# A change to a kernel

A Trainium2 kernel in raw Bass. Each change is traced through the code before it is run; then its result is given, and at the end why.

## The inputs

From the reference program:

~~~python
D_MODEL = 1024
BATCH = 1
SEQ = 256
DEPTH = 2
NORM_EPS = 1e-6
GLA_HEADS = 4
GLA_DV = D_MODEL // 8
GLA_DK = GLA_DV // 2
GLA_LOWRANK = 16
GLA_TAU = 16.0
GLA_CHUNK = 64
NSA_HEADS = 8
NSA_KV_GROUPS = 2
NSA_HEAD_DIM = D_MODEL // 16
CMP_BLOCK = 32
CMP_STRIDE = 16
CMP_HIDDEN = 4 * NSA_HEAD_DIM
SEL_BLOCK = 64
N_SELECT = 8
WINDOW = 512
Q_BLOCK = 128
D_INNER = 2 * D_MODEL
SSM_HEAD_DIM = 64
SSM_HEADS = D_INNER // SSM_HEAD_DIM
SSM_GROUPS = 4
SSM_STATE = 128
CONV_K = 4
SSM_CHUNK = 64
CONV_CH = D_INNER + 2 * SSM_GROUPS * SSM_STATE
FFN_DENSE = ((8 * D_MODEL // 3 + 127) // 128) * 128
N_EXPERTS = 8
TOP_K = 2
FFN_EXPERT = 7 * D_MODEL // 2
N_EVEN = (DEPTH + 1) // 2
N_ODD = DEPTH // 2
HYB_SPLITS = (GLA_HEADS * GLA_DK, GLA_HEADS * GLA_DK, GLA_HEADS * GLA_DV, GLA_LOWRANK, GLA_HEADS * GLA_DV,
              NSA_HEADS * NSA_HEAD_DIM, 6 * NSA_KV_GROUPS * NSA_HEAD_DIM, 3 * NSA_HEADS)
HYB_IN = sum(HYB_SPLITS)
SSM_SPLITS = (D_INNER, CONV_CH, SSM_HEADS)
def setup_inputs(seed=0):
    out = dict(first_inputs(seed))
    for name, value in second_inputs(seed + 1).items():
        if name != "x":
            out[name + "_2"] = value
    return out
def setup_inputs(seed=0):
    import zlib
    import numpy as np
    out = dict(_drawn_inputs(seed))
    spreads = {}
    factors = {'gla_gk_bias': 5.297,
     'nsa_cmp_pe': 4.675,
     'ssm_conv_b': 4.262,
     'ssm_d': 2.986,
     'pre_norm_gain_2': 2.835,
     'post_norm_gain_2': 3.711,
     'b_ada_2': 2.973}
    for name, (base, spread) in spreads.items():
        noise = np.random.default_rng([zlib.crc32(name.encode()), seed]).standard_normal(out[name].shape)
        drawn = base * np.exp(spread * noise) if base else spread * noise
        out[name] = __import__('jax').numpy.asarray(drawn.astype(out[name].dtype))
    for name, factor in factors.items():
        out[name] = (out[name] * factor).astype(out[name].dtype)
    return out
~~~

## The kernel

This version passes the check below. Parts that the changes do not touch are left out, as marked.

~~~python
import math
import numpy as np
import concourse.bass as bass
from concourse import mybir
from contextlib import ExitStack
F32 = mybir.dt.float32
I32 = mybir.dt.int32
ALU = mybir.AluOpType
ACT = mybir.ActivationFunctionType
AX = mybir.AxisListType
D = 1024
T = 256
NT = 2
KD = 8
EPS = 1e-6
NEG = -1e30
SLOT = 4096
RING = 4
DENSE_TILES = 22
EXPERT_TILES = 28
N_EXP = 8
CAP = 96
HYB_ITEMS = (512, 512, 512, 512, 512, 296)
SSM_BLOCKS = 10
INV_2PI = 1.0 / (2.0 * math.pi)
MAGIC = 12582912.0
PI_PARTS = (6.28125, 1.93500518798828125e-3, 3.01991598e-7, 1.1e-14)
def const_layout():
    widths = [
        ("ident", 128), ("triu", 128), ("glam", 128), ("scanm", 256), ("dist", 512),
        ("cmpb", 240), ("cmpm", 240), ("dil", 512), ("caus", 512), ("iota", 8), ("freq", 8),
        ("ones", 128), ("striu", 128), ("iotac", CAP),
    ]
    at, out = 0, {}
    for name, width in widths:
        out[name] = (at, width)
        at += width
    return out, at
def param_layout():
    widths = [("c", 8), ("c2", 8)]
    widths += [(f"b{i}", 24) for i in range(6)] + [(f"n{i}", 8) for i in range(6)]
    widths += [("post0", 8), ("post1", 8), ("fnorm", 8), ("glan", 1), ("gkb", 2), ("convw", 96), ("convb", 24), ("gnorm", 16), ("pe", 32)]
    at, out = 0, {}
    for name, width in widths:
        out[name] = (at, width)
        at += width
    return out, at
def units(tiles):
    return [(f, min(4, tiles - f)) for f in range(0, tiles, 4)]
class Program:
    NAMES = ("tensor", "vector", "scalar", "gpsimd", "sync")
    def __init__(self, nc, ctx, sems):
        self.nc, self.ctx, self.sems = nc, ctx, sems
        self.marks = {}
        self.queue = {n: [] for n in self.NAMES}
        self.sem = {n: self.semaphore(f"s_{n}") for n in self.NAMES[:4]}
        self.count = {n: 0 for n in self.NAMES[:4]}
    def semaphore(self, name):
        if name not in self.sems:
            self.sems[name] = self.ctx.enter_context(self.nc.semaphore(name))
        return self.sems[name]
    def enter_branch(self, flag):
        self.fence()
        self.outer = (self.queue, self.sem, self.count, flag)
        self.queue = {n: [] for n in self.NAMES}
        self.sem = {n: self.semaphore(f"b_{n}") for n in self.NAMES[:4]}
        self.count = {n: 0 for n in self.NAMES[:4]}
    def leave_branch(self):
        self.fence()
        inner = self.queue
        self.queue, self.sem, self.count, flag = self.outer
        for n in self.NAMES:
            self.queue[n].append(([], (flag, inner[n]), "branch"))
    def put(self, name, build, waits, signal=True):
        if signal:
            self.count[name] += 1
        self.queue[name].append((flat(waits), build, (self.sem[name], 1) if signal else None))
        return (self.sem[name], self.count[name])
    def pe(self, build, *waits, signal=True):
        return self.put("tensor", build, waits, signal)
    def dve(self, build, *waits):
        return self.put("vector", build, waits)
    def act(self, build, *waits):
        return self.put("scalar", build, waits)
    def pool(self, build, *waits):
        return self.put("gpsimd", build, waits)
    def dma(self, name, channel, out, in_, *waits):
        channel[1] += 16
        self.queue[name].append((flat(waits), lambda e: e.dma_start(out, in_), (channel[0], 16)))
        return (channel[0], channel[1])
    def channel(self, name):
        return [self.semaphore(name), 0]
    def fence(self):
        marks = [(self.sem[n], self.count[n]) for n in self.NAMES[:4]]
        for n in self.NAMES[:4]:
            self.queue[n].append((flat(marks), None, None))
        return marks
    def emit(self):
        with self.nc.Block() as block:
            for name in self.NAMES:
                self.emit_engine(block, name)
    def emit_engine(self, block, name):
        def walk(eng, steps):
            seen = {}
            for waits, build, update in steps:
                for s, v in waits:
                    if v > seen.get(s.name, 0):
                        eng.wait_ge(s, v)
                        seen[s.name] = v
                if update == "branch":
                    flag, inner = build
                    value = eng.value_load(flag, min_val=0, max_val=2 * T)
                    with eng.If(value > 0):
                        walk(eng, inner)
                elif build is not None:
                    ins = build(eng)
                    if update is not None:
                        ins.then_inc(*update)
        {"tensor": block.tensor, "vector": block.vector, "scalar": block.scalar,
         "gpsimd": block.gpsimd, "sync": block.sync}[name](lambda eng: walk(eng, self.queue[name]))
def flat(waits):
    out = []
    for w in waits:
        if w is None:
            continue
        if isinstance(w, list):
            out += flat(w)
        else:
            out.append(w)
    return out
class Slots:
    def __init__(self, bufs):
        self.bufs, self.last, self.at = bufs, [[] for _ in bufs], 0
    def take(self):
        i = self.at % len(self.bufs)
        self.at += 1
        return i, self.bufs[i], self.last[i]
    def give(self, i, *tokens):
        self.last[i] = list(tokens)
class Ring:
    def __init__(self, P, slots, order):
        self.P, self.slots, self.order = P, slots, order
        self.asked, self.ready = [], {}
        if order is not None:
            self.chan = [P.channel(f"s_w{i}") for i in range(len(slots))]
            for n in range(len(slots)):
                self.load(n, None)
    def load(self, n, after):
        if self.order is None or n >= len(self.order):
            return
        i = n % len(self.slots)
        src, width = self.order[n]
        self.ready[n] = self.P.dma("sync", self.chan[i], self.slots[i][:, 0:width], src, after)
    def next(self, src, width=SLOT):
        n = len(self.asked)
        self.asked.append((src, width))
        return n, self.slots[n % len(self.slots)], self.ready.get(n)
    def done(self, n, *tokens):
        self.load(n + len(self.slots), list(tokens))
class Reload:
    def __init__(self, P, slots, tag):
        self.P, self.slots, self.n = P, slots, 0
        self.chan = [P.channel(f"s_r{i}") for i in range(len(slots))]
        base = tag
        for i, c in enumerate(self.chan):
            c[1] = P.marks.get((base, i), 0)
        self.free = [None for _ in slots]
        self.tag = tag
    def next(self, src, width=SLOT):
        i = self.n % len(self.slots)
        self.n += 1
        ready = self.P.dma("sync", self.chan[i], self.slots[i][:, 0:width], src, self.free[i])
        self.P.marks[self.tag + 1, i] = self.chan[i][1]
        return i, self.slots[i], ready
    def done(self, i, *tokens):
        self.free[i] = list(tokens)
def pipeline(n, stages, lag):
    for i in range(n + lag * (len(stages) - 1)):
        for s, stage in enumerate(stages):
            if 0 <= i - lag * s < n:
                stage(i - lag * s)
def model(nc, d, out):
    with ExitStack() as ctx:
        build_model(nc, d, out, ctx)
def build_model(nc, d, out, ctx):
    CL, CW = const_layout()
    PL, PW = param_layout()
    def sb(name, shape, dt=F32):
        return ctx.enter_context(nc.sbuf_tensor(name, shape, dt))
    cst = sb("cst", [128, CW])
    par = sb("par", [128, PW])
    small = sb("small", [128, 672])
    X = sb("X", [128, NT, D])
    hT = sb("hT", [128, KD, T])
    macc = sb("macc", [128, 3 * D])
    mods = sb("mods", [128, 6, 24])
    gate_bc = sb("gate_bc", [128, D])
    aT = sb("aT", [128, 2, 4, T])
    sil = sb("sil", [128, 2, T])
    st = sb("st", [128, 64])
    postok = sb("postok", [128, 2], I32)
    ring_mem = [sb(f"ring{i}", [128, SLOT]) for i in range(RING)]
    ARENA = 19500
    arena = sb("arena", [128, ARENA])
    banks = [ctx.enter_context(nc.psum_tensor(f"ps{i}", [128, 512], F32)) for i in range(8)]
    d_dtw = sb("dtw", [128, 8, 32])
    cs = sb("cs", [128, 4, 16])
    flag = sb("flag", [128, 1], I32)
    sems = {}
    def schedule(order):
        P = Program(nc, ctx, sems)
        def C(name):
            a, w = CL[name]
            return cst[:, a:a + w]
        def V(name):
            a, w = PL[name]
            return par[:, a:a + w]
        ident, triu, ones = C("ident"), C("triu"), C("ones")
        class Arena:
            def __init__(self):
                self.at = 0
            def reset(self):
                self.at = 0
            def get(self, *shape):
                n = int(np.prod(shape))
                assert self.at + n <= ARENA, (self.at, n)
                ap = arena[:, self.at:self.at + n]
                self.at += n
                if len(shape) == 2:
                    ap = ap.rearrange("p (a b) -> p a b", b=shape[1])
                elif len(shape) == 3:
                    ap = ap.rearrange("p (a b c) -> p a b c", b=shape[1], c=shape[2])
                return ap
        AR = Arena()
        first = P.channel("s_first")
        for dst, src in ((cst[:, :], d["cst"]), (par[:, :], d["par"]), (small[:, :], d["small"]),
                         (X[:, :, :], d["x"].rearrange("(t p) n -> p t n", p=128)),
                         (postok[:, :], d["pos"]), (d_dtw[:, :, :], d["dtw"])):
            tok = P.dma("sync", first, dst, src)
        loaded = tok
        ring = Ring(P, ring_mem, order)
        P.queue["tensor"].append((flat([loaded]), None, None))
        P.queue["vector"].append((flat([loaded]), None, None))
        P.queue["scalar"].append((flat([loaded]), None, None))
        P.queue["gpsimd"].append((flat([loaded]), None, None))
        cmp2 = small[:, 0:256].rearrange("p (j h n) -> p j h n", j=2, h=2)
        gkup = small[0:16, 256:512]
        rows32 = small[:, 512:608].rearrange("p (a n) -> p a n", a=3)
        PB = Slots(banks)
        class Hold:
            def __init__(self, n):
                self.n = n
                self.bufs = PB.bufs[-n:]
                self.last = PB.last[-n:]
                PB.bufs, PB.last = PB.bufs[:-n], PB.last[:-n]
            def back(self):
                PB.bufs = PB.bufs + self.bufs
                PB.last = PB.last + self.last
        def copy_on(which, out_, in_, *waits):
            if which == 0:
                return P.dve(lambda e: e.tensor_copy(out_, in_), *waits)
            return P.act(lambda e: e.activation(out_, in_, ACT.Copy), *waits)
        def tt(out_, a, b, op, *waits):
            return P.dve(lambda e: e.tensor_tensor(out_, a, b, op), *waits)
        def stt(out_, a, s, b, op0, op1, *waits):
            return P.dve(lambda e: e.scalar_tensor_tensor(out=out_, in0=a, scalar=s, in1=b, op0=op0, op1=op1), *waits)
        def ts(out_, a, s1, s2, op0, op1, *waits):
            if op1 is None:
                return P.dve(lambda e: e.tensor_scalar(out_, a, s1, None, op0), *waits)
            return P.dve(lambda e: e.tensor_scalar(out_, a, s1, s2, op0, op1), *waits)
        def recip(out_, a, *waits):
            return P.dve(lambda e: e.reciprocal(out_, a), *waits)
        def actf(out_, in_, f, *waits, bias=0.0, scale=1.0, accum=None):
            if accum is None:
                return P.act(lambda e: e.activation(out_, in_, f, bias=bias, scale=scale), *waits)
            return P.act(lambda e: e.activation(out_, in_, f, bias=bias, scale=scale, accum_out=accum), *waits)
        def mm(out_, a, b, start, stop, *waits, signal=False):
            return P.pe(lambda e: e.matmul(out_, a, b, start=start, stop=stop, skip_group_check=True),
                        *waits, signal=signal)
        def tr(out_, in_, n, *waits):
            return P.pe(lambda e: e.transpose(out_, in_, ident[0:n, 0:n]), *waits)
        def rsqrt(y, v, t0, *waits):
            a = actf(t0, v, ACT.Ln, *waits)
            a = actf(y, t0, ACT.Exp, a, scale=-0.5)
            b = tt(t0, y, v, ALU.mult, a)
            b = tt(t0, t0, y, ALU.mult, b)
            b = ts(t0, t0, -0.5, 1.5, ALU.mult, ALU.add, b)
            return tt(y, y, t0, ALU.mult, b)
        ex = st[:, 0:16]
        sc = st[:, 16:32]
        cc = par[:, 0:16]
        t = actf(ex, cc, ACT.Exp, scale=-1.0)
        t = ts(ex, ex, 1.0, None, ALU.add, None, t)
        t = recip(ex, ex, t)
        t_sc = tt(sc, cc, ex, ALU.mult, t)
        macc_free = [t_sc]
        mod_tok = {}
        def adaln_steps(i):
            col = 16 + (8 if i >= 4 else 0)
            prev = [None]
            def step(k):
                n, w, ready = ring.next(d["mod"][i][k * 128:(k + 1) * 128, :], 3 * D)
                s = st[:, col + k:col + k + 1]
                wv = w[:, 0:3 * D]
                if k == 0:
                    tok = ts(macc[:, :], wv, s, None, ALU.mult, None, ready, list(macc_free))
                else:
                    tok = stt(macc[:, :], wv, s, macc[:, :], ALU.mult, ALU.add, ready, prev[0])
                prev[0] = tok
                ring.done(n, tok)
            def last():
                bi, bank, free = PB.take()
                for j in range(24):
                    tok = mm(bank[:, j:j + 1], macc[:, j * 128:(j + 1) * 128], ones[:, 0:1], True, True,
                             prev[0], free, signal=(j == 23))
                macc_free[:] = [tok]
                m = mods[:, i, :]
                t1 = tt(m, bank[:, 0:24], V(f"b{i}"), ALU.add, tok)
                PB.give(bi, t1)
                t2 = stt(m[:, 8:16], m[:, 8:16], 1.0, V(f"n{i}"), ALU.add, ALU.mult, t1)
                if i >= 4:
                    t1 = tt(m[:, 16:24], m[:, 16:24], V(f"post{i - 4}"), ALU.mult, t1)
                mod_tok[i] = [t1, t2]
            return [lambda k=k: step(k) for k in range(KD)] + [last]
        background = [step for i in range(6) for step in adaln_steps(i)]
        left = list(background)
        def bg(n=1):
            for _ in range(n):
                if left:
                    left.pop(0)()
        def need_mod(i):
            while i not in mod_tok:
                bg()
        def row_bc(dst, cols, n, *waits):
            toks = []
            for c in range(0, n, 4):
                m = min(4, n - c)
                bi, bank, free = PB.take()
                for j in range(m):
                    tok = mm(bank[:, j * 128:(j + 1) * 128], cols[:, c + j:c + j + 1].broadcast_to([128, 128]), ident, True, True,
                             free, *waits, signal=(j == m - 1))
                toks.append(copy_on(1, dst[:, c * 128:(c + m) * 128], bank[:, 0:m * 128], tok))
                PB.give(bi, toks[-1])
            return toks
# ... lines 345 to 371 left out
        def start_phase():
            P.fence()
            AR.reset()
        def feat(w, n, c, bank_ap, m, *waits):
            wv = w[:, 0:8 * n].rearrange("p (k n) -> p k n", k=8)
            for k in range(KD):
                tok = mm(bank_ap, wv[:, k, c:c + m], hT[:, k, :], k == 0, k == 7, *waits, signal=(k == 7))
            return tok
        def tokm(w, n, c, m, t, bank_ap, *waits):
            wv = w[:, 0:8 * n].rearrange("p (k n) -> p k n", k=8)
            for k in range(KD):
                tok = mm(bank_ap, hT[:, k, t * 128:(t + 1) * 128], wv[:, k, c:c + m], k == 0, k == 7, *waits, signal=(k == 7))
            return tok
        def silu_(dst, src, tmp, *waits):
            return actf(dst, src, ACT.Silu, *waits)
        def turn(src, dst, n, *waits, scale=None):
            ends = []
            for k in range(0, n, 2):
                bi, bank, free = PB.take()
                for j in range(2):
                    for t in range(NT):
                        p = tr(bank[:, j * 256 + t * 128:j * 256 + (t + 1) * 128],
                               src[:, t, (k + j) * 128:(k + j + 1) * 128], 128, free, *waits)
                o_, i_ = dst[:, k:k + 2, :], bank[:, :].rearrange("p (a b) -> p a b", a=2)
                if scale is None:
# ... lines 397 to 402 left out
        def out_proj(mT, tiles, src, *waits):
            n_items = tiles // 4
            H = Hold(4)
            for it in range(n_items):
                n, w, ready = ring.next(src[it, :, :])
                wv = w[:, :].rearrange("p (k n) -> p k n", k=4)
                for kk in range(4):
# ... lines 410 to 417 left out
        def add_gated(i, H, tok, tmp):
            gt = row_bc(gate_bc[:, :], mods[:, i, 16:24], 8)
            for t in range(NT):
                for c in range(2):
                    s = slice(c * 512, (c + 1) * 512)
                    a = tt(tmp[:, 2 * t + c, :], H.bufs[2 * t + c][:, :], gate_bc[:, s], ALU.mult, tok, gt)
                    tt(X[:, t, s], X[:, t, s], tmp[:, 2 * t + c, :], ALU.add, a)
                    H.last[2 * t + c] = [a]
            H.back()
        def attend(branches, pairs, finish):
# ... lines 428 to 433 left out
            H = Hold(2)
# ... lines 435 to 490 left out
        def hybrid():
# ... lines 492 to 507 left out
            def hyb_next(m):
                at = off[0]
                off[0] += 8 * m
                bg()
                return ring.next(d["hyb_w_in"][:, at:at + 8 * m], 8 * m)
# ... lines 513 to 567 left out
            S = AR.get(2, 128)
# ... lines 569 to 673 left out
            for j in range(2):
                src = kc2 if j == 0 else vc2
                n, w, ready = ring.next(d["cmp_w1"][j, :, :])
                wv = w[:, :].rearrange("p (m n) -> p m n", m=16)
                bi, bank, free = PB.take()
                for hh in range(2):
                    for m in range(16):
                        rhs = src[:, :, 2 * m:2 * m + 16 * 14 + 1:16]
                        mm(bank[:, hh * 32:hh * 32 + 30], wv[:, m, hh * 128:(hh + 1) * 128], rhs, m == 0, m == 15, ready, free)
                    for m in range(16):
# ... lines 684 to 755 left out
            def hp_(h):
                return slice(64 * (h // 4), 64 * (h // 4) + 64)
# ... lines 758 to 764 left out
            def finish(b, t, bank, sums, toks):
                r = recip(sums, sums, toks)
                r = tt(sums, sums, gb[:, t, 1 + b:24:3], ALU.mult, r)
                a = tt(tmpo[t], bank[:, :].rearrange("p (h n) -> p h n", h=8), sums.unsqueeze(2).broadcast_to([128, 8, 64]),
                       ALU.mult, r, otok[t])
                otok[t] = tt(ob[t], ob[t], tmpo[t], ALU.add, a, ob_tok[t])
                ob_tok[t] = otok[t]
                return [a]
# ... lines 773 to 782 left out
        def ffn(gu, down_, tiles, after_h, load=None):
            load = load or ring
            us = units(tiles)
            H = Hold(4)
            aslots = Slots([aT[:, i, :, :] for i in range(2)])
            sslots = Slots([sil[:, i, :] for i in range(2)])
            state = {}
            def up(u):
                f, nt = us[u]
                ai, ab, afree = aslots.take()
                ends = []
                for it in range(nt // 2):
                    n, w, ready = load.next(gu[f // 2 + it, :, :])
                    for q in range(2):
                        bi, bank, free = PB.take()
                        feat(w, 512, q * 128, bank[:, 0:256], 128, ready, free, after_h)
                        p = feat(w, 512, 256 + q * 128, bank[:, 256:512], 128)
                        si, sl, sfree = sslots.take()
                        a = actf(sl, bank[:, 0:256], ACT.Silu, p, sfree)
                        m = tt(ab[:, 2 * it + q, :], sl, bank[:, 256:512], ALU.mult, a, afree)
                        sslots.give(si, m)
                        PB.give(bi, m)
                        ends.append(m)
                    load.done(n, p)
                state[u] = (ai, ab, ends)
            def down(u):
                if load is ring:
                    bg(3)
                f, nt = us[u]
                ai, ab, ends = state.pop(u)
                n, w, ready = load.next(down_[u * 128:(u + 1) * 128, 0:nt * D], nt * D)
                wv = w[:, :].rearrange("p (k n) -> p k n", k=4)
                for kk in range(nt):
                    k = f + kk
                    for t in range(NT):
                        for c in range(2):
                            tok = mm(H.bufs[2 * t + c][:, :], ab[:, kk, t * 128:(t + 1) * 128], wv[:, kk, c * 512:(c + 1) * 512],
                                     k == 0, k == tiles - 1, ready, ends, H.last[2 * t + c],
                                     signal=(kk == nt - 1 and t == 1 and c == 1))
                load.done(n, tok)
                aslots.give(ai, tok)
                return tok
            up(0)
            for u in range(len(us)):
                if u + 1 < len(us):
                    up(u + 1)
                tok = down(u)
            return H, tok
        def dense():
            start_phase()
            h = norm_mod(1)
            H, tok = ffn(d["dense_gu"], d["dense_down"], DENSE_TILES, h)
            add_gated(1, H, tok, AR.get(4, 512))
        def moe():
# ... lines 837 to 863 left out
                b = P.dve(lambda e, l=l: e.max_index(i8, m8, l), a, prev)
                b = P.dve(lambda e: e.tensor_copy(f8, i8), b)
                c = tt(wk[:, 0:1], m8[:, 1:2], m8[:, 0:1], ALU.subtract, a, prev)
                c = actf(wk[:, 1:2], wk[:, 0:1], ACT.Exp, c)
                c = ts(wk[:, 2:3], wk[:, 1:2], 1.0, None, ALU.add, None, c)
                c = recip(wk[:, 3:4], wk[:, 2:3], c)
                c = tt(wk[:, 4:5], wk[:, 1:2], wk[:, 3:4], ALU.mult, c)
                g, sl = gt[:, t, :], sel[:, t, :]
                x1 = ts(oh, C("iota"), f8[:, 1:2], None, ALU.is_equal, None, b, prev)
                x2 = ts(sl, C("iota"), f8[:, 0:1], None, ALU.is_equal, None, b)
                x3 = ts(g, sl, wk[:, 3:4], None, ALU.mult, None, x2, c)
                x3 = stt(g, oh, wk[:, 4:5], g, ALU.mult, ALU.add, x1, x3)
                x2 = tt(sl, sl, oh, ALU.add, x3)
                prev = [x2]
                gates.append(x2)
            bi, bank, free = PB.take()
            mm(bank[:, 0:8], C("striu"), sel[:, 0, :], True, True, gates, free)
            mm(bank[:, 8:16], C("striu"), sel[:, 1, :], True, False)
            p = mm(bank[:, 8:16], ones, sel[:, 0, :], False, True, signal=True)
            pf, sf, of = (v.rearrange("p t n -> p (t n)") for v in (posm, sel, over))
            a = stt(pf, bank[:, 0:16], 1.0, sf, ALU.add, ALU.mult, p)
            PB.give(bi, a)
            pos_tok = ts(pf, pf, -1.0, None, ALU.add, None, a)
            a = ts(of, pf, float(CAP), None, ALU.is_ge, None, pos_tok)
            r = P.dve(lambda e: e.tensor_reduce(wk[:, 5:6], of, AX.X, ALU.add), a, prev)
            a = tt(of, of, gt.rearrange("p t n -> p (t n)"), ALU.mult, r)
            bi, bank, free = PB.take()
            p = mm(bank[:, 0:1], ones, wk[:, 5:6], True, True, r, free, signal=True)
            fl = P.dve(lambda e: e.tensor_copy(flag[:, :], bank[:, 0:1]), p)
            PB.give(bi, fl)
            disp = Slots([AR.get(NT, CAP) for _ in range(2)])
            comb = Slots([AR.get(NT, CAP) for _ in range(2)])
            combT = Slots([AR.get(NT, 128) for _ in range(2)])
            hgs = Slots([AR.get(KD, CAP) for _ in range(2)])
            aslots = Slots([aT[:, i, :, 0:CAP] for i in range(2)])
            sslots = Slots([AR.get(2 * CAP) for _ in range(3)])
            ysT = AR.get(8, CAP)
            ysb = AR.get(D)
            state = {}
            acc_tok = [[zero, zero], [zero, zero]]
            ys_free = [None, None]
            us = units(EXPERT_TILES)
            def gather(e_):
                di, dm, dfree = disp.take()
                a = [ts(dm[:, t, :], C("iotac"), posm[:, t, e_:e_ + 1], None, ALU.is_equal, None, pos_tok, dfree) for t in range(NT)]
                ci, cm, cfree = comb.take()
                b = [ts(cm[:, t, :], C("iotac"), posm[:, t, e_:e_ + 1], gt[:, t, e_:e_ + 1], ALU.is_equal, ALU.mult,
                        pos_tok, cfree) for t in range(NT)]
                hi, hg, hfree = hgs.take()
                ends = []
                for q in range(2):
                    bi, bank, free = PB.take()
                    for j in range(4):
                        k = 4 * q + j
                        for t in range(NT):
                            p = mm(bank[:, j * CAP:(j + 1) * CAP], xn[:, t, k * 128:(k + 1) * 128], dm[:, t, :], t == 0, t == 1,
                                   a, free, h, signal=(j == 3 and t == 1))
                    es = [actf(hg[:, 4 * q + j, :], bank[:, j * CAP:(j + 1) * CAP], ACT.Identity, p, hfree,
                               bias=mods[:, 3, 4 * q + j:4 * q + j + 1], scale=mods[:, 3, 8 + 4 * q + j:9 + 4 * q + j])
                          for j in range(4)]
                    PB.give(bi, *es)
                    ends += es
                disp.give(di, p)
                bi, bank, free = PB.take()
                for t in range(NT):
                    p = tr(bank[0:CAP, t * 128:(t + 1) * 128], cm[:, t, :], 128, b, free)
                comb.give(ci, p)
                ti, ct, tfree = combT.take()
                c = copy_on(1, ct[0:CAP, :, :], bank[0:CAP, 0:256].rearrange("p (t n) -> p t n", t=2), p, tfree)
                PB.give(bi, c)
                state[e_] = (hi, hg, ends, ti, ct, c)
            def up(e_, u):
                f, nt = us[u]
                hi, hg, hend = state[e_][0:3]
                ai, ab, afree = aslots.take()
                ends = []
                for it in range(nt // 2):
                    n, w, ready = ring.next(d["moe_gu"][e_ * 14 + f // 2 + it, :, :])
                    wv = w[:, :].rearrange("p (k n) -> p k n", k=8)
                    bi, bank, free = PB.take()
                    for q in range(4):
                        for k in range(KD):
                            p = mm(bank[:, q * CAP:(q + 1) * CAP], wv[:, k, q * 128:(q + 1) * 128], hg[:, k, :], k == 0, k == 7,
                                   ready, free, hend, signal=(q == 3 and k == 7))
                    ring.done(n, p)
                    si, sl, sfree = sslots.take()
                    a = actf(sl, bank[:, 0:2 * CAP], ACT.Silu, p, sfree)
                    m = tt(ab[:, 2 * it:2 * it + 2, :], sl.rearrange("p (a n) -> p a n", a=2),
                           bank[:, 2 * CAP:4 * CAP].rearrange("p (a n) -> p a n", a=2), ALU.mult, a, afree)
                    sslots.give(si, m)
                    PB.give(bi, m)
                    ends.append(m)
                if u == len(us) - 1:
                    hgs.give(hi, p)
                state[e_, u] = (ai, ab, ends)
            H = Hold(2)
            def down(e_, u):
                f, nt = us[u]
                ai, ab, ends = state.pop((e_, u))
                n, w, ready = ring.next(d["moe_down"][(e_ * 7 + u) * 128:(e_ * 7 + u + 1) * 128, :])
                wv = w[:, :].rearrange("p (k n) -> p k n", k=4)
                for kk in range(nt):
                    for dt in range(8):
                        y = H.bufs[dt // 4][:, (dt % 4) * CAP:(dt % 4 + 1) * CAP]
                        tok = mm(y, wv[:, kk, dt * 128:(dt + 1) * 128], ab[:, kk, :], f + kk == 0 and dt % 4 == 0,
                                 f + kk == EXPERT_TILES - 1 and dt % 4 == 3, ready, ends, H.last[0], H.last[1],
                                 signal=(kk == nt - 1 and dt == 7))
                ring.done(n, tok)
                aslots.give(ai, tok)
                if u == len(us) - 1:
                    cs_ = []
                    for q in range(2):
                        c = copy_on(q, ysT[:, 4 * q:4 * q + 4, :], H.bufs[q][:, 0:4 * CAP].rearrange("p (a n) -> p a n", a=4),
                                    tok, ys_free[0])
                        H.last[q] = [c]
                        cs_.append(c)
                    state[e_, "y"] = cs_
            def scatter(e_):
                cs_ = state.pop((e_, "y"))
                ti, ct, c = state.pop(e_)[3:6]
                es = []
                for q in range(2):
                    bi, bank, free = PB.take()
                    for j in range(4):
                        p = tr(bank[0:CAP, j * 128:(j + 1) * 128], ysT[:, 4 * q + j, :], 128, cs_, free)
                    es.append(copy_on(q, ysb[0:CAP, q * 512:(q + 1) * 512], bank[0:CAP, :], p, ys_free[1]))
                    PB.give(bi, es[-1])
                ys_free[0] = p
                for t in range(NT):
                    for cc in range(2):
                        s = slice(cc * 512, (cc + 1) * 512)
                        bi, bank, free = PB.take()
                        p = mm(bank[:, :], ct[0:CAP, t, :], ysb[0:CAP, s], True, True, es, c, free, signal=True)
                        a = tt(acc[:, t, s], acc[:, t, s], bank[:, :], ALU.add, p, acc_tok[t][cc])
                        acc_tok[t][cc] = a
                        PB.give(bi, a)
                combT.give(ti, p)
                ys_free[1] = p
            steps = [(e_, u) for e_ in range(N_EXP) for u in range(len(us))]
            gather(0)
            up(0, 0)
            for i, (e_, u) in enumerate(steps):
                if i + 1 < len(steps):
                    up(*steps[i + 1])
                if u == 4 and e_ + 1 < N_EXP:
                    gather(e_ + 1)
                if u == 0 and e_ > 0:
                    scatter(e_ - 1)
                down(e_, u)
            scatter(N_EXP - 1)
            H.back()
            P.enter_branch(flag[0:1, 0:1])
            PB.last = [[] for _ in PB.last]
            own = [arena[:, ARENA - (i + 1) * SLOT:ARENA - i * SLOT] for i in range(2)]
            assert AR.at <= ARENA - 2 * SLOT
            last = {(t, c): None for t in range(NT) for c in range(2)}
            for e_ in range(N_EXP):
                gi, di = e_ * 14, e_ * 7 * 128
                H, tok = ffn(d["moe_gu"][gi:gi + 14, :, :], d["moe_down"][di:di + 7 * 128, :], EXPERT_TILES, None, Reload(P, own, e_))
                for t in range(NT):
                    for c in range(2):
                        s = slice(c * 512, (c + 1) * 512)
                        a = stt(acc[:, t, s], H.bufs[2 * t + c][:, :], over[:, t, e_:e_ + 1], acc[:, t, s], ALU.mult, ALU.add,
                                tok, last[t, c])
                        last[t, c] = a
                        H.last[2 * t + c] = [a]
                H.back()
                P.fence()
            P.leave_branch()
            PB.last = [[] for _ in PB.last]
            gtk = row_bc(gate_bc[:, :], mods[:, 3, 16:24], 8)
            for t in range(NT):
                a = tt(acc[:, t, :], acc[:, t, :], gate_bc[:, :], ALU.mult, gtk, acc_tok[t])
                tt(X[:, t, :], X[:, t, :], acc[:, t, :], ALU.add, a)
        def mamba():
            start_phase()
            h = norm_mod(2)
            P.fence()
            AR.reset()
            z = AR.get(NT, 2048)
            x = AR.get(NT, 2048)
            BC = AR.get(8, T)
            Bm = AR.get(4, 128)
            dtb = AR.get(NT, 32)
            a_ = AR.get(NT, 32)
            cum = AR.get(NT, 32)
            ecum = AR.get(32)
            dte = AR.get(32)
            sp = AR.get(NT, 32)
            sp2 = AR.get(NT, 32)
            base = AR.at
            raw = Slots([AR.get(T + 3) for _ in range(3)])
            cv = Slots([AR.get(T) for _ in range(3)])
            tmpz = Slots([AR.get(512) for _ in range(2)])
            for j in range(4):
                bg()
                n, w, ready = ring.next(d["ssm_w_in"][j, :, :])
                for t in range(NT):
                    bi, bank, free = PB.take()
                    p = tokm(w, 512, 0, 512, t, bank[:, :], ready, free)
                    zi, zt, zfree = tmpz.take()
                    e1 = silu_(z[:, t, j * 512:(j + 1) * 512], bank[:, :], zt, p, zfree)
                    tmpz.give(zi, e1)
                    PB.give(bi, e1)
                ring.done(n, p)
            cw = V("convw").rearrange("p (f k) -> p f k", k=4)
            zero = []
            for r in raw.bufs:
                zero.append(P.dve(lambda e, r=r: e.memset(r[:, 0:3], 0.0)))
            wdt = None
            for j in range(6):
                bg(2)
                n, w, ready = ring.next(d["ssm_w_in"][4 + j, :, :])
                for q in range(4):
                    f = 4 * j + q
                    bi, bank, free = PB.take()
                    p = feat(w, 512, q * 128, bank[:, 0:256], 128, ready, free)
                    ri, r, rfree = raw.take()
                    c0 = copy_on(1, r[:, 3:T + 3], bank[:, 0:256], p, rfree, zero)
                    PB.give(bi, c0)
                    ci, c, cfree = cv.take()
                    dst = BC[:, f - 16, :] if f >= 16 else c
                    b = ts(dst, r[:, 0:T], cw[:, f, 0:1], V("convb")[:, f:f + 1], ALU.mult, ALU.add, c0, cfree)
                    for k in range(1, 4):
                        b = stt(dst, r[:, k:k + T], cw[:, f, k:k + 1], dst, ALU.mult, ALU.add, b)
                    tz = r[:, 3:T + 3]
                    b = silu_(dst, dst, tz, b)
                    raw.give(ri, b)
                    if f < 16:
                        b2, bk2, free2 = PB.take()
                        for t in range(NT):
                            p2 = tr(bk2[:, t * 128:(t + 1) * 128], c[:, t * 128:(t + 1) * 128], 128, b, free2)
                        cv.give(ci, p2)
                        cp = copy_on(1, x[:, :, f * 128:(f + 1) * 128], bk2[:, 0:256].rearrange("p (a b) -> p a b", a=2), p2)
                        PB.give(b2, cp)
                    else:
                        cv.give(ci, *cfree)
                ring.done(n, p)
            dw = d_dtw
            for t in range(NT):
                bi, bank, free = PB.take()
                for k in range(KD):
                    p = mm(bank[:, 0:32], hT[:, k, t * 128:(t + 1) * 128], dw[:, k, :], k == 0, k == 7, free, signal=(k == 7))
                s1, s2 = sp[:, t, :], sp2[:, t, :]
                b = tt(s1, bank[:, 0:32], rows32[:, 0, :], ALU.add, p)
                PB.give(bi, b)
                b2_ = ts(s2, s1, -1.0, None, ALU.mult, None, b)
                b2_ = tt(s2, s1, s2, ALU.max, b2_)
                b2_ = actf(s2, s2, ACT.Exp, b2_, scale=-1.0)
                b2_ = actf(s2, s2, ACT.Ln, b2_, bias=1.0)
                b2_ = stt(dtb[:, t, :], s1, 0.0, s2, ALU.max, ALU.add, b2_)
                ea = actf(s2, rows32[:, 1, :], ACT.Exp, b2_)
                stt(a_[:, t, :], dtb[:, t, :], -1.0, s2, ALU.mult, ALU.mult, b2_, ea)
            P.fence()
            bi, bank, free = PB.take()
            for t in range(NT):
                p = mm(bank[:, t * 32:(t + 1) * 32], triu, a_[:, t, :], True, True, free, signal=True)
            p = mm(bank[:, 64:96], ones, a_[:, 0, :], True, True, signal=True)
            c = copy_on(0, cum[:, :, :], bank[:, 0:64].rearrange("p (a b) -> p a b", a=2), p)
            e1 = tt(dte, bank[:, 64:96], cum[:, 0, :], ALU.subtract, c)
            e1 = actf(dte, dte, ACT.Exp, e1)
            e1 = tt(dte, dte, dtb[:, 0, :], ALU.mult, e1)
            e2 = actf(ecum, cum[:, 1, :], ACT.Exp, c)
            PB.give(bi, e1, c)
            bi, bank, free = PB.take()
            for g in range(4):
                p = tr(bank[:, g * 128:(g + 1) * 128], BC[:, g, 0:128], 128, free)
            c2 = copy_on(1, Bm, bank[:, :].rearrange("p (a b) -> p a b", a=4), p)
            PB.give(bi, c2)
            P.fence()
            AR.at = base
            xd = Slots([AR.get(8, 64) for _ in range(2)])
            xe = Slots([AR.get(8, 64) for _ in range(2)])
            cbm = Slots([AR.get(128) for _ in range(2)])
            Mt = Slots([AR.get(8, 128) for _ in range(2)])
            Sg = AR.get(4, 512)
            yo = AR.get(8, 64)
            y = AR.get(8, 64)
            ss = AR.get(8)
            rr = AR.get(8)
            t8 = AR.get(8)
            ssq = None
            gprev = []
            yo_free = None
            y_free = None
            s_tok = {}
            for t in range(NT):
                for g in range(4):
                    tsl = slice(t * 128, (t + 1) * 128)
                    xg = x[:, t, g * 512:(g + 1) * 512].rearrange("p (r n) -> p r n", r=8)
                    gs = slice(8 * g, 8 * g + 8)
                    di, xdt, dfree = xd.take()
                    a = tt(xdt, xg, dtb[:, t, gs].unsqueeze(2).broadcast_to([128, 8, 64]), ALU.mult, dfree)
                    bi, bank, free = PB.take()
                    p = mm(bank[:, 0:128], BC[:, g, tsl], BC[:, 4 + g, tsl], True, True, free, signal=True)
                    ci, cb, cfree = cbm.take()
                    c = tt(cb, bank[:, 0:128], triu, ALU.mult, p, cfree)
                    PB.give(bi, c)
                    mi, M, mfree = Mt.take()
                    args = []
                    for q in range(2):
                        bi, bank, free = PB.take()
                        for r in range(4):
                            hh = 8 * g + 4 * q + r
                            p = mm(bank[:, r * 128:(r + 1) * 128], a_[:, t, hh:hh + 1].broadcast_to([128, 128]), triu, True, True,
                                   free, signal=(r == 3))
                        for r in range(4):
                            hh = 8 * g + 4 * q + r
                            args.append(ts(M[:, 4 * q + r, :], bank[:, r * 128:(r + 1) * 128], cum[:, t, hh:hh + 1], 0.0,
                                           ALU.subtract, ALU.min, p, mfree))
                        PB.give(bi, args[-1])
                    e = actf(M, M, ACT.Exp, args)
                    m = tt(M, M, cb.unsqueeze(1).broadcast_to([128, 8, 128]), ALU.mult, e, c)
                    cbm.give(ci, m)
# ... lines 1178 to 1180 left out
                    Mt.give(mi, p)
                    xd.give(di, p)
                    bv = bank[:, :].rearrange("p (r n) -> p r n", r=8)
                    y0 = tt(y, xg, rows32[:, 2, gs].unsqueeze(2).broadcast_to([128, 8, 64]), ALU.mult, y_free)
# ... lines 1185 to 1290 left out
                def finish(b, t, bank, sums, tk):
                    r = recip(sums, sums, tk)
                    a = tt(fs, bank[:, :].rearrange("p (h n) -> p h n", h=8), sums.unsqueeze(2).broadcast_to([128, 8, 64]),
                           ALU.mult, r, mprev[0])
                    mprev[0] = tt(mix[:, t, off:off + 512], fs.rearrange("p h n -> p (h n)"), g[:, t, :], ALU.mult, a)
                    return [a]
                def hs(h):
                    return slice(64 * (h % 2), 64 * (h % 2) + 64)
# ... lines 1299 to 1326 left out
        def final_norm():
            start_phase()
            ld = row_bc(gate_bc[:, :], V("fnorm"), 8)
            sq = AR.get(NT, D)
            ss, v, y, t0 = st[:, 32:34], st[:, 34:36], st[:, 36:38], st[:, 38:40]
            toks = [actf(sq[:, t, :], X[:, t, :], ACT.Square, accum=ss[:, t:t + 1]) for t in range(NT)]
            b = ts(v, ss, 1.0 / D, EPS, ALU.mult, ALU.add, toks)
            b = rsqrt(y, v, t0, b)
            for t in range(NT):
                stt(X[:, t, :], X[:, t, :], y[:, t:t + 1], gate_bc[:, :], ALU.mult, ALU.mult, b, ld)
        dbg = d.get("dbg")
        dchan = P.channel("s_dbg") if dbg is not None else None
        def dump(i, src=None):
            if dbg is None:
                return
            marks = P.fence()
            t = P.dma("sync", dchan, dbg[i].rearrange("(t p) n -> p t n", p=128), X[:, :, :] if src is None else src, marks)
            for n_ in P.NAMES:
                P.queue[n_].append(([t], None, None))
        stop = d.get("stop", 99)
        stages = [hybrid, dense, mamba, moe]
        for i_, f in enumerate(stages):
            if i_ < stop:
                f()
                dump(i_)
        if stop > 4:
# ... lines 1353 to 1357 left out
            second(1, rope)
        marks = P.fence()
        fin = P.channel("s_out")
        t = P.dma("sync", fin, out.rearrange("(t p) n -> p t n", p=128), X[:, :, :], marks)
        P.queue["sync"].append(([t], None, None))
        if stop <= 4:
            for n_ in list(ring.ready):
                P.queue["sync"].append(([ring.ready[n_]], None, None))
        if order is not None:
            P.emit()
        return ring.asked
    schedule(schedule(None))
def constants():
    CL, CW = const_layout()
    c = np.zeros((128, CW), np.float32)
    def put(name, a):
        at, w = CL[name]
        c[:, at:at + w] = np.asarray(a, np.float32).reshape(128, w)
# ... lines 1376 to 1378 left out
    put("striu", p[:, None] < p[None, :])
    put("iotac", np.broadcast_to(np.arange(CAP), (128, CAP)))
    up = p[:, None] <= p[None, :]
    put("triu", up)
# ... lines 1383 to 1404 left out
def fm(v):
    return np.asarray(v).reshape(-1, 128).T
def by_k(w):
    return w.reshape(8, 128, -1).transpose(1, 0, 2)
def gu_items(w, tiles):
    g = w.reshape(8, 128, 2, tiles // 2, 256)
    return g.transpose(3, 1, 0, 2, 4).reshape(tiles // 2, 128, SLOT)
def down_items(w, tiles):
    n = (tiles + 3) // 4
    t = w.reshape(tiles, 128, D)
    if tiles % 4:
        t = np.concatenate([t, np.zeros((4 * n - tiles, 128, D), w.dtype)])
    return t.reshape(n, 4, 128, D).transpose(0, 2, 1, 3).reshape(n * 128, SLOT)
def layout(i):
# ... lines 1419 to 1457 left out
    a["ssm_w_out"] = down_items(g["ssm_w_out"][0], 16).reshape(4, 128, SLOT)
    a["moe_gu"] = np.concatenate([gu_items(g["moe_w_gu"][0, e], EXPERT_TILES) for e in range(N_EXP)])
    a["moe_down"] = np.concatenate([down_items(g["moe_w_down"][0, e], EXPERT_TILES) for e in range(N_EXP)])
    a["w_in2"] = np.concatenate([g["w_in_2"][l].reshape(8, 128, 8, 512).transpose(2, 1, 0, 3).reshape(8, 128, SLOT) for l in range(2)])
    a["w_out2"] = np.concatenate([down_items(g["w_out_2"][l], 8).reshape(2, 128, SLOT) for l in range(2)])
    return {n: np.ascontiguousarray(v) for n, v in a.items()}
def kernel(_dbg=False, _stop=99, **inputs):
# ... lines 1465 to 1470 left out
    d = {n: nc.dram_tensor(f"in_{n}", a.shape, _mybir.dt.from_np(a.dtype), kind="ExternalInput").ap() for n, a in laid.items()}
    d["mod"] = [d[f"mod{j}"] for j in range(6)]
    out = nc.dram_tensor("out", (T, D), F32, kind="ExternalOutput").ap()
    if _dbg:
        d["dbg"] = nc.dram_tensor("dbg", (8, T, D), F32, kind="ExternalOutput").ap()
# ... lines 1476 to 1480 left out
~~~

## The check

Each version is built for the chip and then run in the instruction-level simulator with its race detector on. The run must end, and the outputs must be finite and agree with the reference within bounds. A version can fail by a data race, a semaphore race, a deadlock, NaN or inf, wrong values, a read of memory that it has not written, or a refusal by the build. The simulator fills memory that was never written with NaN and refuses most reads of bytes that still belong to an earlier tile.

## Change 1, to the kernel above

~~~diff
--- before.py
+++ after.py
@@ -19,7 +19,7 @@
 DENSE_TILES = 22
 EXPERT_TILES = 28
 N_EXP = 8
-CAP = 96
+CAP = 48
 HYB_ITEMS = (512, 512, 512, 512, 512, 296)
 SSM_BLOCKS = 10
 INV_2PI = 1.0 / (2.0 * math.pi)
@@ -51,7 +51,6 @@
     NAMES = ("tensor", "vector", "scalar", "gpsimd", "sync")
     def __init__(self, nc, ctx, sems):
         self.nc, self.ctx, self.sems = nc, ctx, sems
-        self.marks = {}
         self.queue = {n: [] for n in self.NAMES}
         self.sem = {n: self.semaphore(f"s_{n}") for n in self.NAMES[:4]}
         self.count = {n: 0 for n in self.NAMES[:4]}
@@ -158,20 +157,14 @@
     def done(self, n, *tokens):
         self.load(n + len(self.slots), list(tokens))
 class Reload:
-    def __init__(self, P, slots, tag):
+    def __init__(self, P, slots):
         self.P, self.slots, self.n = P, slots, 0
         self.chan = [P.channel(f"s_r{i}") for i in range(len(slots))]
-        base = tag
-        for i, c in enumerate(self.chan):
-            c[1] = P.marks.get((base, i), 0)
         self.free = [None for _ in slots]
-        self.tag = tag
     def next(self, src, width=SLOT):
         i = self.n % len(self.slots)
         self.n += 1
-        ready = self.P.dma("sync", self.chan[i], self.slots[i][:, 0:width], src, self.free[i])
-        self.P.marks[self.tag + 1, i] = self.chan[i][1]
-        return i, self.slots[i], ready
+        return i, self.slots[i], self.P.dma("sync", self.chan[i], self.slots[i][:, 0:width], src, self.free[i])
     def done(self, i, *tokens):
         self.free[i] = list(tokens)
 def pipeline(n, stages, lag):
@@ -1016,10 +1009,11 @@
             PB.last = [[] for _ in PB.last]
             own = [arena[:, ARENA - (i + 1) * SLOT:ARENA - i * SLOT] for i in range(2)]
             assert AR.at <= ARENA - 2 * SLOT
+            again = Reload(P, own)
             last = {(t, c): None for t in range(NT) for c in range(2)}
             for e_ in range(N_EXP):
                 gi, di = e_ * 14, e_ * 7 * 128
-                H, tok = ffn(d["moe_gu"][gi:gi + 14, :, :], d["moe_down"][di:di + 7 * 128, :], EXPERT_TILES, None, Reload(P, own, e_))
+                H, tok = ffn(d["moe_gu"][gi:gi + 14, :, :], d["moe_down"][di:di + 7 * 128, :], EXPERT_TILES, None, again)
                 for t in range(NT):
                     for c in range(2):
                         s = slice(c * 512, (c + 1) * 512)
~~~

### Trace

1. Hunks in order.
   - `CAP` goes 96 -> 48. This touches the width of `iotac`, `disp`, `comb`, `hgs`, `sslots`, `ysT`, the `aT` slices, the PSUM column offsets, the `CAP` rows of `ct` and `ysb`, and the threshold of `over`.
   - `Program.marks` is removed.
   - `Reload` loses `tag` and the carried counts. It keeps channels `s_r0` and `s_r1`, the slot counter `n` and `free`.
   - `again = Reload(P, own)` is built once in the branch, and all eight `ffn` calls use it.

2. Shapes with 48.
   - `iotac` is the last constant. `put("iotac", np.broadcast_to(np.arange(CAP), (128, CAP)))` follows the width, and `CW` sizes the `cst` tile from the same layout.
   - `gather` writes columns `j*48` to `(j+1)*48`, at most 192. `up` writes four blocks, 192 columns, and reads 0:96 for the SiLU and 96:192 for the product. The view `sl.rearrange("p (a n) -> p a n", a=2)` is 2 x 48, which matches.
   - Everything fits in one 512-column bank, and all arena tiles sized by `CAP` shrink.

3. Do the PSUM bits survive the new offsets? In `down`, `start` is true only for `f + kk == 0 and dt % 4 == 0`. That clears the bank, then blocks dt%4 = 1..3 find clear bits and overwrite, and later kk add. The Trainium skill's PSUM page says exactly this: an unflagged matmul overwrites where the bit is clear. In `gather`, each j finishes t=0 and t=1 before the next j starts, so a later clear hits no open sum. Offsets 48, 96 and 144 are disjoint. Closed.

4. Partial rows. Transposes write `bank[0:48, ...]` and the copies read `bank[0:CAP]`, the same 48 rows. The scatter matmul contracts `ct[0:48]` with `ysb[0:48]`, all written by the copies that `c` and `es` name. Rows 48 to 127 are never read. Operands start at partition 0.

5. Does the smaller capacity change which code runs? There are 256 tokens with two experts each: 512 assignments. Capacity is 8 x 48 = 384, so at least 128 overflow for any routing. `flag` is therefore above 0 and the branch runs. At 96 it could be skipped, so the branch has to be traced in full.

6. Flag value. Unselected entries have `pf = (rank+1)*0 - 1 = -1`, below 48. Selected entries have rank 0 and up. `tensor_reduce` runs before `of` is multiplied by the gates, so `wk[:, 5:6]` is a count. The ones matmul sums it to between 128 and 512. `value_load(flag, min_val=0, max_val=2 * T)` allows 512.

7. Does `sync` read `flag` too early, since `fence` covers only four engines? The DVE write `fl` is given to its bank, and PE waits for it before reusing that bank for an expert. Each later `ring.done` puts a load on `sync` that waits for a PE count. The last is `down(7, 6)`, whose load n+4 exists because the second layers ask for at least that many more items. Since that PE count follows `fl`, the read is ordered.

8. First loads into `own`. These are arena columns 15404:19500 and 11308:15404, and `free` is None. The assertion `AR.at <= ARENA - 2 * SLOT` keeps the current expert tiles below 11308. Mamba's accesses to the tail precede the `start_phase` fence, which PE passed long before the PE count that `sync` waited for in step 7. Nothing unordered touches those bytes.

9. Reload inside one expert. `up(0)` takes loads 0 and 1 (slots 0, 1, values 16, 16), and `up(1)` takes 2 and 3 (values 32, 32). `down(0)` takes 4 (slot 0, value 48). Load 2 waits `free[0]`, the `p` of load 0's last matmul. That matmul waited for `s_r0 >= 16`, so there is never a second increment in flight on one channel. Matmuls finish in program order by the skill's TensorE page, so the last token covers earlier readers of the slot.

10. Expert boundary. An expert makes 14 + 7 = 21 loads, n = 0..20. Expert 1 starts at n = 21, slot 1, and waits `free[1]`, the token of load 19. Load 22 goes to slot 0 and waits for load 20. The old form reset `free` to None here, where `sync` has no fence; the new form supplies that wait. The returned slot and `self.slots[i]` agree, so the odd count does no harm. The middle load 84 is slot 0, value 16*43 = 688. The last is n = 167, slot 1, value 16*84 = 1344. Counts rise steadily with no reset.

11. Can the branch deadlock? Every `load.next` is followed by its readers and `load.done` before the next `next`. DMA order equals PE consumption order, and each DMA waits only for earlier PE work. `aT` has two slots: `up(0)` and `up(1)` fill them, and `down(0)` frees one before `up(2)`. Four banks are held and four rotate. No cycle.

12. Tokens in the branch. `enter_branch` swaps to `b_` semaphores with counts 0. `PB.last` is emptied, and the four engines have waited for all outer work. `after_h` is None. With `load` not `ring`, `bg(3)` is not called, so no background step enters the branch. New `aslots` and `sslots` start empty each expert, but `P.fence()` ends the previous one. `leave_branch` fences again before `PB.last` is cleared a second time.

13. Values. The compact path drops ranks of 48 and above, since `iotac` stops at 47. `over` holds the gate for exactly those ranks. The branch adds `H * over` into `acc` before the final gate, with `last[t, c]` chaining the DVE updates. All 28 tiles are seven units of four, so `down_[..., 0:4096]` is complete. The two paths add to the full mixture. `hT` must hold the modulated input of this phase; its writer is in `norm_mod`, left out, and no printed expert code overwrites it.

14. Name check. No printed line still uses `P.marks` or `tag`. `Reload` is built once. In the dry pass `P.dma` just queues closures, as it does for real.

15. Weighing. The riskiest new access is the DMA of load 21 over the slot that expert 0 still reads, in a branch now always taken. The retained `self.free[i]` wait closes it. The residual risk is the branch itself, with `hT` written out of sight. The forecast is a pass.

Verdict before the run: it passes the check (chance of passing: 85 in 100).

### Result

The version passed the check.

## Why change 1 passed

A near version failed with a data race:

~~~text
RaceCondition: Single-core race (core 0)
WRITE(arena) without proper synchronization with prior op WRITE(arena) that updates s_r0 to 176, but this WRITE only waited on s_r0 >= 160. Both are SDMA packets (numbered per (queue, engine) ring, over the whole run, in the order their producers registered them): prior is packets on HWDGE queue of SP (qSPDynamicHW) engines 0,1,2,3,4,5,6,7,8,9,10,11,12,13,14,15 (#287 on engine 0); current is packets on HWDGE queue of SP (qSPDynamicHW) engines 0,1,2,3,4,5,6,7,8,9,10,11,12,13,14,15 (#288 on engine 0): same ring (engine 0), but no packet from #287 up to (not including) #288 carries DMB or WB, and [cut]
[cut]
~~~

From that version to this one:

~~~diff
--- before.py
+++ after.py
@@ -52,5 +52,4 @@
     def __init__(self, nc, ctx, sems):
         self.nc, self.ctx, self.sems = nc, ctx, sems
-        self.marks = {}
         self.queue = {n: [] for n in self.NAMES}
         self.sem = {n: self.semaphore(f"s_{n}") for n in self.NAMES[:4]}
@@ -159,18 +158,12 @@
         self.load(n + len(self.slots), list(tokens))
 class Reload:
-    def __init__(self, P, slots, tag):
+    def __init__(self, P, slots):
         self.P, self.slots, self.n = P, slots, 0
         self.chan = [P.channel(f"s_r{i}") for i in range(len(slots))]
-        base = tag
-        for i, c in enumerate(self.chan):
-            c[1] = P.marks.get((base, i), 0)
         self.free = [None for _ in slots]
-        self.tag = tag
     def next(self, src, width=SLOT):
         i = self.n % len(self.slots)
         self.n += 1
-        ready = self.P.dma("sync", self.chan[i], self.slots[i][:, 0:width], src, self.free[i])
-        self.P.marks[self.tag + 1, i] = self.chan[i][1]
-        return i, self.slots[i], ready
+        return i, self.slots[i], self.P.dma("sync", self.chan[i], self.slots[i][:, 0:width], src, self.free[i])
     def done(self, i, *tokens):
         self.free[i] = list(tokens)
@@ -1017,8 +1010,9 @@
             own = [arena[:, ARENA - (i + 1) * SLOT:ARENA - i * SLOT] for i in range(2)]
             assert AR.at <= ARENA - 2 * SLOT
+            again = Reload(P, own)
             last = {(t, c): None for t in range(NT) for c in range(2)}
             for e_ in range(N_EXP):
                 gi, di = e_ * 14, e_ * 7 * 128
-                H, tok = ffn(d["moe_gu"][gi:gi + 14, :, :], d["moe_down"][di:di + 7 * 128, :], EXPERT_TILES, None, Reload(P, own, e_))
+                H, tok = ffn(d["moe_gu"][gi:gi + 14, :, :], d["moe_down"][di:di + 7 * 128, :], EXPERT_TILES, None, again)
                 for t in range(NT):
                     for c in range(2):
~~~

The weakest place is the boundary between experts in the overflow branch. `fence` makes four engines wait but leaves out `sync`, which issues the weight loads. With `CAP = 48` the compact path holds 8 x 48 = 384 of 512 assignments, so the branch always runs.

One expert makes 14 + 7 = 21 loads. Slot 0 takes 11 of them, so load 20 brings `s_r0` to 11 x 16 = 176. Load 20 itself waited for the matmuls of load 18, which had waited for 160.

The near version built `Reload(P, own, e_)` for each expert. It carried the counts on, but reset `self.free` to None. Expert 1's first load into slot 0 therefore had only the old 160 behind it. The message names exactly this: prior write to 176, current write that "only waited on s_r0 >= 160". That the pair is load 20 and the next expert's first load is derived from the counts.

Here `again = Reload(P, own)` lives across experts. Load 21 takes slot 1 behind load 19's token, and load 22 takes slot 0 behind load 20's token, through `self.free[i]`. The rule that both writes need an ordering wait comes from the message; the Trainium skill's DMA page agrees that one queue does not order two DMAs.

On a chip. No chip run of this version is shown, and a pass in the simulator leaves that open.

The trace in hindsight. The forecast was right. Step 10 decided it: 21 loads per expert, `sync` outside the fence, and the retained token where the old form reset `free` to None. Its counts recompute: load 84 is the 43rd on slot 0, 688; load 167 is the 84th on slot 1, 1344. 

Step 5 rightly found that the branch is now always taken. That is likely also why the kernel before the change passed with the same reset of `free`: at 96 its capacity was 768 and the branch could be skipped.

The pass settles the doubt of step 13 about `hT`, whose writer in `norm_mod` is left out, for this simulator run. Step 7 leans on later ring items whose requests are partly left out; the run reported no race there.

To carry over. When a change makes a conditional path run, check at each loop boundary that a rebuilt buffer helper keeps the release tokens as well as the semaphore counts, especially if the fence omits the engine that issues its DMAs.
